# A change to a kernel

A Trainium2 kernel in Tile. Each change is traced through the code before it is run; then its result is given, and at the end why.

## The inputs

From the reference program:

~~~python
D_MODEL = 1024
BATCH = 1
SEQ = 128
DEPTH = 2
DEC_BATCH = 1
DEC_SEQ = 512
PAST_LEN = 128
GRID_W = 64
N_AH_LAYERS = (DEPTH + 1) // 2
N_ML_LAYERS = DEPTH // 2
A_HEADS = 4
A_KV_HEADS = 2
A_GROUP = A_HEADS // A_KV_HEADS
A_HEAD_DIM = 128
A_Q = A_HEADS * A_HEAD_DIM
A_KV = A_KV_HEADS * A_HEAD_DIM
Q_BLOCK = 128
ROPE_THETA = 10000.0
HY_CH = D_MODEL // 2
HY_BANDS = 8
HY_EMB = 1 + 2 * HY_BANDS
HY_W = 64
HY_TARGET = 1e-2
HY_FAST_PCT = 0.3
HY_SLOW_PCT = 1.5
HY_MAX_DECAY = math.log(HY_TARGET) / HY_FAST_PCT
HY_MIN_DECAY = math.log(HY_TARGET) / HY_SLOW_PCT
AH_IN = A_Q + 2 * A_KV + 3 * HY_CH
AH_OUT = A_Q + HY_CH
ML_HEADS = 8
ML_HEAD_DIM = D_MODEL // ML_HEADS
ML_W = ML_HEADS * ML_HEAD_DIM
ML_IN = 4 * ML_W + 4 * ML_HEADS
ML_CHUNK = 64
D_FF = 2816
NORM_EPS = 1e-6
NEG_BIG = -1e30
kernel_name = 'hybrid_diffusion_step'
~~~

The reference program's inputs, by name, type and shape:

~~~text
x_prompt: float32 [1, 128, 1024]
x_sample: float32 [1, 512, 1024]
cache_attn_k: float32 [1, 1, 128, 2, 128]
cache_attn_v: float32 [1, 1, 128, 2, 128]
state_mlstm_C: float32 [1, 1, 2, 8, 128, 128]
state_mlstm_n: float32 [1, 1, 2, 8, 128]
state_mlstm_m: float32 [1, 1, 2, 8]
c: float32 [1, 1024]
c_ctx: float32 [1024]
w_mod: float32 [2, 1024, 6144]
b_mod: float32 [2, 6144]
norm_mix_pre: float32 [2, 1024]
norm_mix_post: float32 [2, 1024]
norm_ffn_pre: float32 [2, 1024]
norm_ffn_post: float32 [2, 1024]
ffn_w_up: float32 [2, 1024, 5632]
ffn_conv_w: float32 [2, 3, 5632]
ffn_conv_b: float32 [2, 5632]
ffn_w_down: float32 [2, 2816, 1024]
ah_w_in: float32 [1, 1024, 2560]
ah_w_out: float32 [1, 1024, 1024]
attn_q_norm: float32 [1, 128]
attn_k_norm: float32 [1, 128]
hy_conv_w: float32 [1, 3, 1536]
hy_conv_b: float32 [1, 1536]
hy_w1: float32 [1, 17, 64]
hy_b1: float32 [1, 64]
hy_w2: float32 [1, 64, 64]
hy_b2: float32 [1, 64]
hy_w3: float32 [1, 64, 1024]
hy_b3: float32 [1, 1024]
hy_sin_freq: float32 [1, 2, 64]
hy_skip: float32 [1, 512]
ml_w_in: float32 [1, 1024, 4128]
ml_b_gates: float32 [1, 32]
ml_conv_w: float32 [1, 3, 2048]
ml_conv_b: float32 [1, 2048]
ml_head_norm: float32 [1, 1024]
ml_w_out: float32 [1, 1024, 1024]
~~~

## The kernel

This version passes the check below. Parts that the changes do not touch are left out, as marked.

~~~python
import math
from contextlib import ExitStack
import numpy as np
import concourse.bass as bass
import concourse.tile as tile
from concourse import mybir
from concourse._compat import with_exitstack
F32 = mybir.dt.float32
FR = mybir.dt.float32r
I32 = mybir.dt.int32
AF = mybir.ActivationFunctionType
ALU = mybir.AluOpType
AX = mybir.AxisListType
P = 128
D = 1024
KT = D // P
LS, LP = 512, 128
# ... lines 18 to 22 left out
HALVES = ((0, 1, 2), (3, 4))
# ... lines 24 to 28 left out
HE = 17
HW = 64
NEG = -1e30
MAGIC = 12582912.0
RSQ = 0x5F3759DF
VEC = {}
_n = 0
for _name, _w in (
    ("g_mix0", 8), ("g_ffn0", 8), ("g_mix1", 8), ("g_ffn1", 8),
    ("fw0", 132), ("fb0", 44), ("fw1", 132), ("fb1", 44),
# ... lines 39 to 45 stand in the diff
NV = _n
def bc(ap, shape):
    return ap.broadcast_to(list(shape))
class Order:
    LAT = 125.0
    def __init__(self):
        self.t = dict.fromkeys(("PE", "DVE", "ACT", "POOL", "SP"), 0.0)
        self.wrote = {}
        self.last = {}
        self.sides = []
        self.ready = set()
        self.cap = {"mm": 3, "aux": 2}
        self.slots = {k: [0.0] * n for k, n in self.cap.items()}
        self.fin = 0.0
        self.cold = 4500.0
        self.after = None
# ... lines 62 to 65 left out
    def blocks(ap):
# ... lines 67 to 69 left out
        for st, n in d[1:]:
            if st > 0:
                hi += st * (n - 1)
            else:
                lo += st * (n - 1)
# ... lines 75 to 83 left out
    def issue(self, eng, cost, outs, ins, lat=0.0):
        t = max(self.t[eng], self.avail(ins) + self.LAT)
        for o in outs + [i for i in ins if str(i.space) == bass.MemoryType.PSUM]:
            x = self.last.get(o.name)
            if x is not None and x[1] != eng:
# ... lines 89 to 102 left out
        for o in list(outs) + list(ins):
            x = self.last.get(o.name)
            if x is None or x[0] < f:
# ... lines 106 to 108 left out
        self.after = self.avail(aps)
    def spawn(self, gen, after=()):
        self.sides.append([max(self.clock, self.avail(after)), gen, ()])
    def when(self, s):
# ... lines 113 to 115 left out
        return s[0] if all(k in self.ready for k in r) else None
    def step(self, s):
# ... lines 118 to 121 left out
        except StopIteration:
            self.sides = [x for x in self.sides if x is not s]
# ... lines 124 to 126 left out
        if self.after is not None:
# ... lines 128 to 130 left out
        elif d is not None:
            s[0] = self.clock + d
        self.fin = keep
    def pump(self):
        while True:
            for s in self.sides:
                w = self.when(s)
                if w is not None and w <= self.clock:
# ... lines 139 to 142 left out
    def first(self):
        return min(((w, n) for n, w in enumerate(map(self.when, self.sides)) if w is not None), default=(None, 0))
    def advance(self):
        w, n = self.first()
        assert w is not None, [(x[1].__name__, x[2]) for x in self.sides]
        self.step(self.sides[n])
    def until(self, t):
        self.pump()
        while True:
            w, n = self.first()
            if w is None or w >= max(t, self.clock):
                return
            self.step(self.sides[n])
    def need(self, keys):
        for k in keys:
            while k not in self.ready:
                self.advance()
    def drain(self):
        while self.sides:
            self.advance()
    def take(self, kind):
        while not self.slots[kind]:
# ... lines 165 to 171 left out
    def gave(self, kind, ap):
        self.slots[kind].append(self.last[ap.name][0])
class Lane:
    def __init__(self, od, engine, key):
        self.od, self.engine, self.key = od, engine, key
# ... lines 177 to 190 left out
    def __getattr__(self, op):
        f = getattr(self.engine, op)
        def call(*args, **kw):
# ... lines 194 to 198 left out
            if op == "dma_start":
# ... lines 200 to 202 left out
                self.od.dma = max(getattr(self.od, "dma", 0.0), self.od.t["SP"], self.od.avail(ins)) + n / 400.0
                f_ = self.od.dma + 2000.0
# ... lines 205 to 217 left out
class Task:
    def __init__(self, run, src=None, prep=None, hold=False, keys=()):
        self.run, self.src, self.prep, self.hold, self.keys = run, src, prep, hold, keys
        self.w = None
class Bunch:
    def __init__(self, nc, od):
        self.tensor = nc.tensor
        self.vector, self.scalar = Lane(od, nc.vector, "DVE"), Lane(od, nc.scalar, "ACT")
        self.gpsimd, self.sync = Lane(od, nc.gpsimd, "POOL"), Lane(od, nc.sync, "SP")
@with_exitstack
def hybrid_step(ctx: ExitStack, tc: tile.TileContext, A: dict, O: dict):
    od = Order()
    nc = Bunch(tc.nc, od)
# ... lines 231 to 236 stand in the diff
    mmp = ctx.enter_context(tc.tile_pool(name="mmp", bufs=3, space=bass.MemoryType.PSUM))
    auxp = ctx.enter_context(tc.tile_pool(name="auxp", bufs=2, space=bass.MemoryType.PSUM))
    def const(shape, name, src=None, dt=F32):
        t = cst.tile(shape, dt, tag=name, name=name)
        if src is not None:
            nc.sync.dma_start(t, src)
        return t
    def page(name, dt=F32):
# ... lines 245 to 252 stand in the diff
        return t
    def aux(name):
        t = auxp.tile([P, 512], F32, tag="aux", name=name)
        od.got("aux", t)
        return t
    def MM(out, lhsT, rhs, start=True, stop=True):
        r = nc.tensor.matmul(out, lhsT, rhs, start=start, stop=stop)
        n = 1
        for d in rhs.shape[1:]:
            n *= d
        t = max(107.0, n / 2.4 + 2.5)
        t = t if rhs.dtype == FR else max(214.0, 4 * n / 2.4 + 5.0)
        od.issue("PE", t, [out], [lhsT, rhs], 100.0)
        LOG.append((r.ins.name, "PE", od.t["PE"]))
    def TR(out, in_, idn=None):
        r = nc.tensor.transpose(out, in_, ident if idn is None else idn)
# ... lines 269 to 272 left out
    ones = const([P, P], "ones")
    nc.vector.memset(ones, 1.0)
    def V(name, i=0, n=1, p0=0, p1=P):
        o = VEC[name][0]
        return vec[p0:p1, o + i : o + i + n]
    def split(h, l, src):
        nc.scalar.copy(h, src)
        nc.vector.tensor_tensor(l, src, h.bitcast(F32), op=ALU.subtract)
    def rsqrt(ss, n, scale, name, eps=EPS):
        v, y, a = small(name + "v", n), small(name + "y", n), small(name + "a", n)
# ... lines 283 to 285 left out
        for _ in range(3):
# ... lines 287 to 291 left out
    def mm3(out, lhs, rhs, first=True, last=True):
        for q, (a, b) in enumerate(SPLIT3):
            MM(out, lhs[a], rhs[b], first and q == 0, last and q == 2)
    PARTS = ((0, CUT, P), (CUT, T, 512))
    def fm_part(ps, w, act, part):
        c0, c1, o = PARTS[part]
        for k in range(KT):
            if k % 2 == 0:
                od.until(od.avail([x[:, k * P : (k + 2) * P] for x in w] + [x[:, c0:c1] for x in act[k] + act[k + 1]]))
            mm3(ps[:, o : o + c1 - c0], [x[:, k * P : (k + 1) * P] for x in w],
                [x[:, c0:c1] for x in act[k]], k == 0, k == KT - 1)
            if k % 2:
                yield
    def fm_task(src, act, name, evac, needs=()):
        def run(w):
            od.need(needs)
            od.take("mm")
            ps = mm(name)
            yield from fm_part(ps, w, act, 0)
            yield from fm_part(ps, w, act, 1)
            evac(ps[:, P : P + T])
            od.gave("mm", ps)
        return Task(run, src)
    def fm_head(specs, act, needs_a, needs_b):
        st = [None] * len(specs)
        def early(n):
            def run(w):
                od.need(needs_a)
                od.take("mm")
                st[n] = (mm(specs[n][1]), w)
                yield from fm_part(st[n][0], w, act, 0)
            return Task(run, specs[n][0], hold=True)
        def late(n):
            def run(_):
                od.need(needs_b)
                ps, w = st[n]
                yield from fm_part(ps, w, act, 1)
                specs[n][2](ps[:, P : P + T])
                od.gave("mm", ps)
                release()
            return Task(run)
        return [early(n) for n in range(len(specs))] + [late(n) for n in range(len(specs))]
    def tm_tasks(lhs, src, nk, tiles, name, finish, prep=None, needs=lambda k: (), single=False):
        pss = {}
        def make(k):
            def run(w):
                od.need(needs(k))
                for i in tiles:
                    if k == 0:
                        od.take("mm")
                        pss[i] = mm(f"{name}_{i}")
                    a = lhs(k, i)
                    od.until(od.avail(list(w) + list(a)))
                    for q, (x, y) in enumerate(SPLIT3):
                        for n in range(2):
                            s = slice(n * 512, n * 512 + 512)
                            MM(pss[i][:, s], a[x], w[y][:, s], k == 0 and q == 0, k == nk - 1 and q == 2)
                    if k == nk - 1 and single:
                        finish(pss[i], i)
                    yield
                if k == nk - 1 and not single:
                    finish(dict(pss), tiles)
            return Task(run, src(k), prep=None if prep is None else (lambda: prep(k)), keys=needs(k))
        return [make(k) for k in range(nk)]
    def conv(ps, wname, bname, m, nm, name):
        z = page(name)
        w = lambda t: V(wname, t * nm + m)
        nc.scalar.activation(z[:, 0:T], ps, AF.Identity, bias=V(bname, m), scale=w(1))
# ... lines 360 to 362 left out
            nc.vector.scalar_tensor_tensor(
                z[:, a : b - 1], ps[:, a + 1 : b], w(2), z[:, a : b - 1], op0=ALU.mult, op1=ALU.add)
        return z
    cs = const([P, KT, 4], "cs", dt=FR)
    sc = const([P, 16], "sc")
    nc.scalar.activation(sc, V("c", 0, 16), AF.Tanh, scale=0.5)
    nc.vector.scalar_tensor_tensor(sc, sc, 1.0, V("c", 0, 16), op0=ALU.add, op1=ALU.mult)
# ... lines 370 to 439 stand in the diff
        n = len(tiles)
        ss = small(name + "ss", n)
        xn = {}
        for j, i in enumerate(tiles):
            xn[i] = row(f"{name}n{i}") if junk is None else junk
            nc.scalar.activation(xn[i], xs[i], AF.Square, accum_out=ss[:, j : j + 1])
            if junk is not None:
                xn[i] = xs[i]
        yield
        r = rsqrt(ss, n, 1.0 / D, name)
        for j, i in enumerate(tiles):
            if j % 2:
                nc.vector.tensor_scalar(xn[i], xs[i], r[:, j : j + 1], None, op0=ALU.mult)
            else:
                nc.scalar.mul(xn[i], xs[i], r[:, j : j + 1])
        yield [("mod", l, s), ("mod", l, s + 1)]
        sh, gs = mods[l, s], mods[l, s + 1]
        for i in tiles:
            g = 0 if i < 4 else 1
            tk = slice(i * P, (i + 1) * P)
            od.side_after(xn[i])
            for b in range(2):
                yield "aux"
                ps = aux(f"{name}t{i}{b}")
# ... lines 464 to 467 left out
                for q in range(4):
                    k = 4 * b + q
                    t = slice(q * P, (q + 1) * P)
                    nc.vector.tensor_scalar(y[:, t], ps[:, t], gs[:, k, g : g + 1], sh[:, k, g : g + 1],
                                            op0=ALU.mult, op1=ALU.add)
                od.gave("aux", ps)
                for q in range(4):
                    k = 4 * b + q
                    split(act[k][0][:, tk], act[k][1][:, tk], y[:, q * P : (q + 1) * P])
                yield 0
            od.ready.add((key, l, i))
    def boundary(pss, tiles, l, s, xs, nxt, name, key):
        n = len(tiles)
        ss = small(name + "ss", n)
        t = {}
        for j, i in enumerate(tiles):
            t[i] = row(f"{name}t{i}")
            nc.scalar.activation(t[i], pss[i], AF.Square, accum_out=ss[:, j : j + 1])
            if xs[i] is None:
                xs[i] = row(f"x{i}")
                nc.sync.dma_start(xs[i], A["x"][i * P : (i + 1) * P, :])
        yield
        r = rsqrt(ss, n, 1.0 / D, name)
        yield [("mod", l, s)]
        for j, i in enumerate(tiles):
            nc.vector.scalar_tensor_tensor(t[i], pss[i], r[:, j : j + 1], mods[l, s, 0 if i < 4 else 1],
                                           op0=ALU.mult, op1=ALU.mult)
            od.gave("mm", pss[i])
        for i in tiles:
            nc.vector.tensor_tensor(xs[i], xs[i], t[i], op=ALU.add)
            if nxt is None:
                nc.sync.dma_start(O["y"][i * P : (i + 1) * P, :], xs[i])
        if nxt is None:
            return
        yield
        yield from pre_norm(xs, tiles, l + (s == 5), 3 if s == 2 else 0, nxt, name + "n", key)
# ... lines 504 to 508 left out
    def sin_arg(ps, fname, bname, name):
        x = page(name + "x")[:HW, :T]
        k = page(name + "k")[:HW, :T]
        nc.vector.tensor_scalar(x, ps, V(bname, 0, 1, 0, HW), V(fname, 0, 1, 0, HW), op0=ALU.add, op1=ALU.mult)
# ... lines 513 to 518 left out
    def block(b):
        if b == 4:
            return slice(LS, T)
        t0 = (b // 2) + 2 * P * (b % 2)
        return slice(t0, t0 + 2 * P - 1, 2)
    hy = {}
    def forward(ft, src_c, src_s, cols, C, S, name):
        n = cols.stop - cols.start
        for comp, src, dst in ((0, src_c, C), (1, src_s, S)):
            yield "mm"
            ps = mm(f"{name}f{comp}")
            for par in range(2):
                for q in range(2):
                    o = (par * 2 + comp) * 256 + ft * P
                    MM(ps[:, par * 512 : par * 512 + n], hy["dft"][q][:, o : o + P],
                       src[par * 2 + q][:, cols], q == 0, q == 1)
            t = page(f"{name}o{comp}")[:, 0:n]
            nc.scalar.copy(t, ps[:, 512 : 512 + n])
# ... lines 537 to 541 left out
            od.gave("mm", ps)
            yield
    def filters():
        z, w, w3 = hy["z"], hy["w"], hy["w3"]
        src, wt = z[:HE], w[:HE, 0:HW]
        for n, (fn, bn) in enumerate((("hf0", "hb1"), ("hf1", "hb2"))):
            yield "mm"
            ps = mm(f"hyp{n}")
            MM(ps[:HW, 0:512], wt, src[:, 0:512])
            MM(ps[:HW, 512:T], wt, src[:, 512:T])
            x = sin_arg(ps[:HW, 0:T], fn, bn, f"hys{n}")
            od.gave("mm", ps)
            h = page(f"hyh{n}")
            nc.scalar.activation(h[:HW, :T], x, AF.Sin)
            src, wt = h[:HW], w[:HW, HW : 2 * HW]
# ... lines 557 to 559 left out
        c = slice(0, HC)
        for b in range(5):
            yield "mm"
            ps = mm(f"hyf{b}")
            for n in range(2):
                MM(ps[:, n * 512 : n * 512 + 512], h[: HW + 1, block(b)], w3[: HW + 1, n * 512 : n * 512 + 512])
# ... lines 566 to 569 left out
            nc.scalar.copy(fb[:, c], ps[:, 512:1024])
            nc.vector.tensor_tensor(s_[:, c], ps[:, 0:512], fb[:, c], op=ALU.add)
            nc.vector.tensor_tensor(d_[:, c], ps[:, 0:512], fb[:, c], op=ALU.subtract)
            od.gave("mm", ps)
# ... lines 574 to 579 left out
        yield act_keys("am", 0, range(NTT))
        G = []
        for ft in range(2):
            gc, gs = row(f"gc{ft}"), row(f"gs{ft}")
            yield from forward(ft, hs, hd, c, gc, gs, f"g{ft}")
            G.append((gc, gs))
        gp = row("gp")
        yield "mm"
        ps = mm("gpp")
        for q, s_ in enumerate((hs[4], hd[4])):
            MM(ps[:, q * 512 : q * 512 + 512], hy["dfp"][:, q * P : (q + 1) * P], s_[:, c])
        nc.scalar.copy(gp, ps)
        od.gave("mm", ps)
        hy["G"], hy["gp"] = G, gp
        od.ready.add("G")
    vx, vt, yv, mix = {}, {}, {}, {}
    def gated_value(i, z1, zv):
# ... lines 597 to 606 left out
        for b in range(5):
            nc.scalar.copy(vt[b][:, i * P : (i + 1) * P], ps[:, b * P : (b + 1) * P])
        od.gave("mm", ps)
        od.ready.add(("vt", i))
    def load_idft():
        hy["dfi"] = [row(f"dfi{q}") for q in range(2)]
# ... lines 613 to 616 left out
    def inverse(i, ab, yp):
        ch = slice(i * P, (i + 1) * P)
        cl = (i % 2) * P
        ps = mm(f"iy{i}")
        for par in range(2):
            for n, (ft, comp) in enumerate(((0, 0), (0, 1), (1, 0), (1, 1))):
                o = (par * 2 + comp) * 256
                MM(ps[:, par * 256 : par * 256 + 256],
                   ab[par * 2 + comp][:, ft * 256 + cl : ft * 256 + cl + P],
                   hy["dfi"][ft][:, o : o + 256], n == 0, n == 3)
        for q in range(2):
            MM(ps[:, 512:T], yp[q][:, ch], hy["dip"][:, q * P : (q + 1) * P], q == 0, q == 1)
        ys = vx[i][:, 0:LS].rearrange("p (t a) -> p t a", a=2)
        nc.vector.scalar_tensor_tensor(ys, ys, V("hskip", i), ps[:, 0:LS].rearrange("p (a t) -> p t a", a=2),
                                       op0=ALU.mult, op1=ALU.add)
        nc.vector.scalar_tensor_tensor(vx[i][:, LS:T], vx[i][:, LS:T], V("hskip", i), ps[:, LS:T],
                                       op0=ALU.mult, op1=ALU.add)
        od.gave("mm", ps)
        od.ready.add(("y", i))
    def long_conv():
        yield ["G"]
        G, gp = hy["G"], hy["gp"]
        yield "mm"
        ps = mm("vpp")
        for q in range(2):
            MM(ps[:, q * 512 : q * 512 + 512], hy["dfp"][:, q * P : (q + 1) * P], vt[4][:, 0:HC])
        vp = row("vpc")
        nc.scalar.copy(vp, ps)
        od.gave("mm", ps)
# ... lines 646 to 653 left out
        for hf in range(2):
            cols = slice(hf * 256, hf * 256 + 256)
            ab = [page(f"ab{hf}{q}")[:, 0:512] for q in range(4)]
            for ft in range(2):
                C, S = page(f"vc{ft}{hf}")[:, 0:512], page(f"vs{ft}{hf}")[:, 0:512]
                yield from forward(ft, vt, vt, cols, C, S, f"v{ft}{hf}")
                two = lambda x: x.rearrange("p (a b) -> p a b", a=2)
                gc, gs = (two(x)[:, :, cols] for x in G[ft])
# ... lines 662 to 668 left out
                a, b = slice(0, 256), slice(256, 512)
                o = slice(ft * 256, ft * 256 + 256)
# ... lines 671 to 682 left out
    def hy_out(i, z):
        yield [("y", i)]
        nc.gpsimd.tensor_tensor(vx[i][:, 0:T], z[:, 0:T], vx[i][:, 0:T], op=ALU.mult)
        mix[4 + i] = vx[i]
        od.ready.add(("mix", 4 + i))
    at = {}
    def attn_setup():
        at["rope"] = page("rope")[:, 0:512].rearrange("p (i a b) -> p i a b", i=4, a=2)
        nc.sync.dma_start(at["rope"], A["rope"])
        at["qkg"] = row("qkg")[:, 0:768].rearrange("p (a b) -> p a b", a=6)
# ... lines 693 to 698 left out
    def qkv_evac(ps, i):
        nc.scalar.copy(at["v"][i], ps[:, 768:1024])
        six = lambda x: x.rearrange("p (a b) -> p a b", a=6)
        sq = row(f"qsq{i}")
        n3 = six(sq[:, 0:768])
        nc.scalar.activation(sq[:, 0:768], ps[:, 0:768], AF.Square)
        ss = small(f"qss{i}", 6)
        nc.vector.tensor_reduce(ss, n3, axis=AX.X, op=ALU.add)
        r = rsqrt(ss, 6, 1.0 / DH, f"qn{i}")
        nc.vector.tensor_tensor(n3, six(ps[:, 0:768]), bc(r.unsqueeze(2), [P, 6, P]), op=ALU.mult)
        if i == 4:
            nc.sync.dma_start(O["new_v"], at["v"][i])
        od.gave("mm", ps)
# ... lines 712 to 715 left out
        else:
            t = six(page(f"qrt{i}")[:, 0:384])
            u = six(page(f"qru{i}")[:, 0:384])
            c = bc(at["rope"][:, i, 0, :].unsqueeze(1), [P, 6, 64])
            s = bc(at["rope"][:, i, 1, :].unsqueeze(1), [P, 6, 64])
# ... lines 721 to 729 left out
        tk = slice(i * P, (i + 1) * P)
        for g in range(2):
            yield "aux"
            pt = aux(f"qkt{i}{g}")
            for a in range(3):
                TR(pt[:, a * P : (a + 1) * P], n3[:, 3 * g + a, :])
            for a in range(3):
                nc.scalar.copy(at["T"][3 * g + a][:, tk], pt[:, a * P : (a + 1) * P])
            od.gave("aux", pt)
            yield
        od.ready.add(("qk", i))
    scale = DH ** -0.5
    def scores(kv, i, a):
        h, nm = 2 * kv + a, f"{2 * kv + a}{i}"
        tk = slice(i * P, (i + 1) * P)
# ... lines 745 to 747 left out
        if i < 4:
            MM(ps[:, 0:512], q, k[:, 0:LS])
            MM(ps[:, 512:640], q, at["kc"][:, kv * P : (kv + 1) * P])
        else:
            MM(ps[:, 0:P], q, k[:, LS:T])
        s = ps[:, 0 : nk * P]
        mx, su, rr = small(f"mx{nm}", 1), small(f"su{nm}", 1), small(f"rr{nm}", 1)
# ... lines 755 to 757 left out
        nc.scalar.activation(p, s, AF.Exp, bias=mx, scale=scale, accum_out=su)
        od.gave("mm", ps)
        return p, su, rr
    def attend():
        units = [(kv, i, a) for kv in range(2) for i in range(NTT) for a in range(2)]
        pth, seen = {}, {}
        def transposed(u, p):
            kv, i, a = u
            nk = 5 if i < 4 else 1
            pt = mm(f"pt{kv}{i}{a}")
            for b in range(nk):
                TR(pt[:, b * P : (b + 1) * P], p[:, b * P : (b + 1) * P])
            pth[u] = page(f"pt{kv}{i}{a}")
            nc.scalar.copy(pth[u][:, 0 : nk * P], pt[:, 0 : nk * P])
            od.gave("mm", pt)
        def values(u):
            kv, i, a = u
            nk = 5 if i < 4 else 1
            h, tk = 2 * kv + a, slice(i * P, (i + 1) * P)
# ... lines 777 to 784 left out
            od.gave("aux", po)
            seen[h] = seen.get(h, 0) + 1
            if seen[h] == NTT:
                od.ready.add(("mix", h))
        def unit(u):
# ... lines 790 to 801 left out
            yield "aux"
            values(u)
        for u in units:
            od.spawn(unit(u))
    def out_proj(mix, wname, order, l, nxt, xs, halves, name):
        r = []
        key = lambda k: ("mix", l, order[k]) if l else ("mix", order[k])
        cur = {}
        for half in halves:
            c0, c1 = half[0] * P, half[-1] * P + P
            def prep(k, c0=c0, c1=c1, name=name):
                hh, hl = page(f"{name}h{k}{c0}", FR), page(f"{name}l{k}{c0}", FR)
                split(hh[:, 0 : c1 - c0], hl[:, 0 : c1 - c0], mix[order[k]][:, c0:c1])
                cur[c0, k] = hh, hl
            r += tm_tasks(
                lambda k, i, c0=c0: [x[:, i * P - c0 : i * P - c0 + P] for x in cur[c0, k]],
                lambda k: A[wname][order[k] * P : (order[k] + 1) * P, :], KT, half, f"{name}{half[0]}",
                lambda ps, t: od.spawn(boundary(ps, t, l, 2, xs, nxt(), f"{name}p{t[0]}", "af")),
                prep=prep, needs=lambda k, n=len(half): [key(q) for q in range(KT)] if n == 3 else [key(k)])
        return r
    def act_keys(tag, l, tiles):
        return [(tag, l, i) for i in tiles]
    def up_specs(l, act, hid):
        specs = []
        st = {}
        def gate(j):
            def f(ps):
                g = conv(ps, f"fw{l}", f"fb{l}", j, 2 * NJ, f"zg{l}{j}")
                nc.scalar.activation(g[:, 0:T], g[:, 0:T], AF.Gelu)
                st[j] = g
            return f
        def value(j):
            def f(ps):
                v = conv(ps, f"fw{l}", f"fb{l}", NJ + j, 2 * NJ, f"zu{l}{j}")
                hid[j] = page(f"hid{l}{j}")
                nc.gpsimd.tensor_tensor(hid[j][:, 0:T], st.pop(j)[:, 0:T], v[:, 0:T], op=ALU.mult)
            return f
        for j in range(NJ):
            specs.append((A["w_up"][l, j], f"g{l}{j}", gate(j)))
            specs.append((A["w_up"][l, NJ + j], f"u{l}{j}", value(j)))
        return specs
    def weave(tasks, extra, start):
        out = list(tasks[:start])
        rest = tasks[start:]
        n = 0
        for q, t in enumerate(rest):
            out.append(t)
            while n < len(extra) and n * len(rest) < (q + 1) * len(extra):
                out.append(extra[n])
                n += 1
        return out + extra[n:]
    NPRE = 3
    def ffn(l, act, nxt, xs, extra):
        hid, cur = {}, {}
        specs = up_specs(l, act, hid)
        ka, kb = act_keys("af", l, HALVES[0]), act_keys("af", l, HALVES[1])
        ts = fm_head(specs[:NPRE], act, ka, kb)
        ts += [fm_task(s, act, n, f) for s, n, f in specs[NPRE:]]
        ts = weave(ts, extra, 2 * NPRE)
        for half in HALVES:
            c0, c1 = half[0] * P, half[-1] * P + P
            def prep(k, c0=c0, c1=c1):
                hh, hl = page(f"hh{l}{k}{c0}", FR), page(f"hl{l}{k}{c0}", FR)
                split(hh[:, 0 : c1 - c0], hl[:, 0 : c1 - c0], hid[k][:, c0:c1])
                cur[c0, k] = hh, hl
            ts += tm_tasks(
                lambda k, i, c0=c0: [x[:, i * P - c0 : i * P - c0 + P] for x in cur[c0, k]],
                lambda k: A["w_down"][l, k * P : (k + 1) * P, :], NJ, half, f"dn{l}{half[0]}",
                lambda ps, t: od.spawn(boundary(ps, t, l, 5, xs, nxt and nxt(), f"f{l}p{t[0]}", "am")),
                prep=prep)
        return ts
    class Lazy:
        def __init__(self, name):
            self.name, self.t = name, None
        def __call__(self):
            if self.t is None:
# ... lines 878 to 885 left out
    def gates(pg):
        gi, gf = page("gi")[:R, :T], page("gf")[:R, :T]
        nc.scalar.activation(gi, pg[0:R], AF.Identity, bias=V("gb", 0, 1, 0, R))
        nc.scalar.activation(gf, pg[64 : 64 + R], AF.Identity, bias=V("gb", 0, 1, 64, 64 + R))
        od.spawn(gate_chain(gi, gf))
    def gate_chain(gi, gf):
# ... lines 892 to 897 left out
        mp, dm, ws = small("mp", 5)[:R], small("dm", 5)[:R], small("ws", 5)[:R]
# ... lines 899 to 902 left out
        nc.scalar.activation(t1, t1, AF.Ln, bias=1.0)
        yield
        nc.vector.scalar_tensor_tensor(lf, gf, 0.0, t1, op0=ALU.min, op1=ALU.subtract)
        f8, b8 = slice(0, 8), slice(32, 40)
        for rows, d in ((f8, lambda ap: ap), (b8, lambda ap: ap[:, ::-1])):
            nc.vector.tensor_tensor_scan(d(b_[rows]), d(cm[rows]), d(lf[rows]), 0.0, ALU.mult, ALU.add)
            nc.vector.tensor_tensor_scan(d(m_[rows, 0:LS]), d(lf[rows, 0:LS]), d(gi[rows, 0:LS]),
                                         V("m0", 0, 1, rows.start, rows.stop), ALU.add, ALU.max)
# ... lines 911 to 915 left out
        nc.vector.tensor_copy(mp[f8, 0:1], V("m0", 0, 1, 0, 8))
        nc.vector.tensor_copy(mp[f8, 1:4], m_[f8, 127:384:128])
        nc.vector.tensor_copy(mp[b8, 3:4], V("m0", 0, 1, 32, 40))
# ... lines 919 to 927 left out
        nc.vector.tensor_tensor(c5(wi), c5(ng), bc(mp.unsqueeze(2), [R, 5, P]), op=ALU.add)
        nc.vector.tensor_tensor(c5(wt), c5(aa), bc(dm.unsqueeze(2), [R, 5, P]), op=ALU.add)
# ... lines 930 to 936 left out
        mhl = page("mhl", FR)[:104, :T]
        nc.gpsimd.memset(mhl.bitcast(F32), 0.0)
        nc.scalar.copy(mhl[0:R], ng)
        nc.vector.tensor_tensor(mhl[64:104], ng, mhl[0:R].bitcast(F32), op=ALU.subtract)
        sel = cst.tile([104, R], FR, tag="sel", name="sel")
        nc.scalar.copy(sel, V("idst", 0, 40, 0, 104))
        wsd = page("wsd")[:R, 0:80].rearrange("p (d h c) -> p d h c", d=2, h=8)
        for d in range(2):
            nc.vector.tensor_tensor(wsd[:, d], bc(ident[:R, 32 * d : 32 * d + 8].unsqueeze(2), [R, 8, 5]),
                                    bc(ws.unsqueeze(1), [R, 8, 5]), op=ALU.mult)
        yield
        col = row("col")[:, 0:800].rearrange("p (c q g) -> p c q g", c=5, q=4)
        for cc in ((0, 1, 2), (3, 4)):
            yield "aux"
            ps = aux(f"colp{cc[0]}")
            for c in cc:
                for q, src in enumerate((aa, wi, em, wt)):
                    o = (c - cc[0]) * 160 + q * R
                    TR(ps[:, o : o + R], src[:, c * P : (c + 1) * P], ident[:R, :R])
            nc.scalar.copy(col[:, cc[0] : cc[-1] + 1],
                           ps[:, 0 : 160 * len(cc)].rearrange("p (c q g) -> p c q g", c=len(cc), q=4))
            od.gave("aux", ps)
            yield
        yield "aux"
        ps = aux("wsp")
        MM(ps[:, 0:80], ones[:R, :], wsd.rearrange("p d h c -> p (d h c)"))
        wsb = cst.tile([P, 2, 8, 5], F32, tag="wsb", name="wsb")
        nc.scalar.copy(wsb.rearrange("p d h c -> p (d h c)"), ps[:, 0:80])
        od.gave("aux", ps)
        ml.update(mhl=mhl, sel=sel, col=col, wsb=wsb)
        od.ready.add("gates")
    mix1 = {}
    hp = {}
    def head_specs(h):
# ... lines 971 to 978 left out
        def value(ps):
            v = page(f"mvs{h}")
            nc.scalar.copy(v[:, 0:T], ps)
            hp[h, "v"] = v
        def ogate(ps):
# ... lines 984 to 986 left out
            od.spawn(head_mix(h), [o[:, 0:T]])
# ... lines 988 to 991 left out
    def head_mix(h):
# ... lines 993 to 1000 left out
        nc.scalar.copy(v1[:, :, 0:P], c5(ps[:, 0:T]))
        od.gave("mm", ps)
# ... lines 1003 to 1009 left out
        for d in range(2):
            t = page(f"kw{h}{d}")
            nc.vector.tensor_tensor(c5(t[:, 0:T]), c5(ps[:, 0:T]),
                                    bc(col[:, :, 3, 32 * d + h].unsqueeze(2), [P, 5, P]), op=ALU.mult)
            kw.append(t)
        od.gave("mm", ps)
# ... lines 1016 to 1018 left out
        for c in range(5):
            s = slice(c * P, (c + 1) * P)
            MM(ps[:, s], k[:, s], q[:, s])
        ssb = page(f"ss{h}")
        nc.scalar.activation(ssb[:, 0:T], ps[:, 0:T], AF.Copy, scale=0.25 * kscale)
        od.gave("mm", ps)
        yield
        ww = []
        for d in range(2):
# ... lines 1028 to 1030 left out
            lhs = bc(sel[:, g : g + 1], [104, P])
            MM(mb[:, 0:LS], lhs, mhl[:, 0:LS])
            MM(mb[:, LS:T], lhs, mhl[:, LS:T])
            w = page(f"w{h}{d}")
            for c in range(5):
                s = slice(c * P, (c + 1) * P)
                nc.vector.scalar_tensor_tensor(w[:, s], mb[:, s], col[:, c, 0, g : g + 1], msk[:, d, :],
                                               op0=ALU.add, op1=ALU.add)
            od.gave("mm", mb)
# ... lines 1040 to 1044 left out
        for d in range(2):
# ... lines 1046 to 1049 left out
            yield "aux"
            pd = aux(f"dl{nm}")
            for n in range(3):
                c = seq[n]
                MM(pd[:, n * 129 : n * 129 + 129], kw[d][:, c * P : (c + 1) * P], v1[:, c, :])
# ... lines 1055 to 1058 left out
            od.gave("aux", pd)
            yield "aux"
            pc = aux(f"pc{nm}")
            MM(pc[:, 0:P], v1[:, 4, 0:P], kw[d][:, LS:T])
            MM(pc[:, P : P + 1], kw[d][:, LS:T], v1[:, 4, P : P + 1])
            co = page(f"co{nm}")
            nc.scalar.copy(co[:, 0:P], pc[:, 0:P])
            nc.sync.dma_start(O["new_C"][d, h], co[:, 0:P])
            nc.vector.tensor_copy(ml["n"][:, 8 * d + h : 8 * d + h + 1], pc[:, P : P + 1])
            od.gave("aux", pc)
# ... lines 1069 to 1073 left out
            for c in range(4):
                MM(t4[:, c, 0:129], q[:, c * P : (c + 1) * P], cb[:, c, :])
            nc.vector.tensor_tensor(nu[:, 0:4, :], t4[:, :, 0:129],
                                    bc(col[:, 0:4, 1, g].unsqueeze(2), [P, 4, 129]), op=ALU.mult)
            od.gave("mm", ps)
# ... lines 1079 to 1082 left out
            for c in range(4):
                MM(i4[:, c, 0:129], w[:, c * P : (c + 1) * P], v1[:, c, :])
            yield "aux"
            pin = aux(f"pi{nm}")
            MM(pin[:, 0:129], w[:, LS:T], v1[:, 4, :])
            nc.vector.tensor_tensor(nu[:, 0:4, :], nu[:, 0:4, :], i4[:, :, 0:129], op=ALU.add)
            nc.scalar.copy(nu[:, 4, :], pin[:, 0:129])
            od.gave("mm", ps)
            od.gave("aux", pin)
            dn = small(f"dn{nm}", 5)
# ... lines 1093 to 1096 left out
            if d == 0:
                nc.vector.tensor_tensor(c5(hs[:, 0:T]), nu[:, :, 0:P], bc(dn.unsqueeze(2), [P, 5, P]), op=ALU.mult)
            else:
                nc.vector.tensor_tensor(nu[:, :, 0:P], nu[:, :, 0:P], bc(dn.unsqueeze(2), [P, 5, P]), op=ALU.mult)
# ... lines 1101 to 1103 left out
        ss = small(f"hss{h}", 5)
        sq = page(f"hsq{h}")
        for c in range(5):
            s = slice(c * P, (c + 1) * P)
# ... lines 1108 to 1111 left out
        nc.vector.tensor_tensor(c5(hs[:, 0:T]), c5(hs[:, 0:T]), bc(r.unsqueeze(2), [P, 5, P]), op=ALU.mult)
        yield
        yield "mm"
        ps = mm(f"hT{h}")
        for c in range(5):
            TR(ps[:, c * P : (c + 1) * P], hs[:, c * P : (c + 1) * P])
        nc.vector.scalar_tensor_tensor(o[:, 0:T], ps[:, 0:T], V("mnorm", h), o[:, 0:T], op0=ALU.mult, op1=ALU.mult)
        od.gave("mm", ps)
        mix1[h] = o
# ... lines 1121 to 1127 stand in the diff
            z = conv(ps, "hw", "hb", m, 12, f"zh{m}")
            zz[m] = z
            if m >= 8:
                od.spawn(gated_value(m - 8, zz.pop(m - 4), zz.pop(m)))
                if m == 11:
                    od.spawn(hyena_rest())
            elif m < 4:
                od.spawn(hy_out(m, zz.pop(m)))
        return (A["w_u"][m], f"u{m}", f)
    def hyena_rest():
# ... lines 1138 to 1166 stand in the diff
        ml["n"] = const([P, 16], "ntile")
        yield
    tasks.append(Task(consts1))
    hsp = [x for h in range(NMH) for x in head_specs(h)]
    hsp = [(A["w_gate"], "gates", gates)] + hsp
# ... lines 1172 to 1181 stand in the diff
    def fin_n(_):
        nc.sync.dma_start(O["new_n"], ml["n"])
        yield
    tasks.append(Task(fin_n))
    tasks += ffn(1, act3, None, xs, mod_tasks(1, 5))
    wt_tasks = [t for t in tasks if t.src is not None]
    state = {"dma": 0, "split": 0, "live": 0}
    AHEAD, BUFS = 2, 3
# ... lines 1190 to 1217 stand in the diff
        prefetch()
    state["cur"] = 0
    hy["z"], hy["w"], hy["w3"] = page("hyz"), page("hyw"), row("hyw3")
    nc.sync.dma_start(hy["z"][:HE, :T], A["hy_z"])
    nc.sync.dma_start(hy["w"][:HE, 0:HW], A["hy_w1"])
    nc.sync.dma_start(hy["w"][:HW, HW : 2 * HW], A["hy_w2"])
    nc.sync.dma_start(hy["w3"][: HW + 1, :], A["hy_w3"])
    issue(3)
    hy["dft"] = [row(f"dft{q}") for q in range(2)]
    hy["dfp"] = page("dftp")
    od.spawn(filters())
# ... lines 1229 to 1233 left out
    def prologue_x():
        junk = row("junk")
        x = [row(f"xa{i}") for i in range(NTT)]
        for i in range(NTT):
            nc.sync.dma_start(x[i], A["x"][i * P : (i + 1) * P, :])
        od.spawn(pre_norm(x, list(range(NTT)), 0, 0, act0(), "pn0", "am", junk), x)
    od.spawn(load_filters())
    prologue_x()
    for t in tasks:
# ... lines 1243 to 1248 stand in the diff
            release()
    od.drain()
def _consts():
    f64 = np.float64
    out = {"ident": np.eye(P, dtype=np.float32)}
    def parts(n, t, f, sc=1.0):
        a = 2.0 * np.pi * (f[:, None] + 0.5) * t[None, :] / n
        return np.cos(a) * sc, np.sin(a) * sc
# ... lines 1257 to 1289 left out
    row = np.repeat(np.arange(LS // 64), 64).astype(np.float32)
    colp = np.tile(np.arange(64), LS // 64).astype(np.float32)
    inv = (np.float32(10000.0) ** (-np.arange(32, dtype=np.float32) / np.float32(32))).astype(np.float32)
    ang = np.concatenate([row[:, None] * inv, colp[:, None] * inv], -1).astype(np.float32).astype(f64)
    rope = np.stack([np.cos(ang), np.sin(ang)], 1)
    out["rope"] = rope.reshape(4, P, 2, 64).transpose(1, 0, 2, 3)
    cm = np.ones((40, T))
# ... lines 1297 to 1304 left out
    return {k: np.ascontiguousarray(v.astype(np.float32)) for k, v in out.items()}
def _layout(i):
    f = np.float32
    A = _consts()
    A["x"] = np.concatenate([i["x_sample"][0], i["x_prompt"][0]], 0)
    def tiles(w):
        k, m = w.shape
        return np.ascontiguousarray(w.reshape(k // P, P, m // P, P).transpose(2, 1, 0, 3)).reshape(m // P, P, k)
# ... lines 1313 to 1320 stand in the diff
    A["w_out1"] = i["ml_w_out"][0]
    A["w_up"] = np.stack([tiles(i["ffn_w_up"][l]) for l in range(2)])
    A["w_down"] = i["ffn_w_down"]
    ml = i["ml_w_in"][0]
    A["w_ml"] = tiles(ml[:, : 4 * D])
    gate = np.zeros((D, P), f)
    gb = np.zeros((P, 1), f)
    for q in range(4):
        gate[:, 32 * q : 32 * q + 8] = ml[:, 4 * D + 8 * q : 4 * D + 8 * q + 8]
        gb[32 * q : 32 * q + 8, 0] = i["ml_b_gates"][0][8 * q : 8 * q + 8]
    A["w_gate"] = tiles(gate)[0]
    A["hy_w1"], A["hy_w2"] = i["hy_w1"][0], i["hy_w2"][0]
    A["hy_w3"] = np.concatenate([i["hy_w3"][0], i["hy_b3"]], 0)
    A["qk_gain"] = np.broadcast_to(
# ... lines 1335 to 1342 left out
    def put(name, a):
        vec[: a.shape[0], VEC[name][0] : VEC[name][1]] = a
    for l in range(2):
        put(f"g_mix{l}", cols(i["norm_mix_pre"][l]))
        put(f"g_ffn{l}", cols(i["norm_ffn_pre"][l]))
        put(f"fw{l}", cols(i["ffn_conv_w"][l].reshape(-1)))
        put(f"fb{l}", cols(i["ffn_conv_b"][l]))
    put("hw", cols(i["hy_conv_w"][0].reshape(-1)))
    put("hb", cols(i["hy_conv_b"][0]))
    put("hskip", cols(i["hy_skip"][0]))
    put("mw", cols(i["ml_conv_w"][0].reshape(-1)))
    put("mb", cols(i["ml_conv_b"][0]))
    put("mnorm", cols(i["ml_head_norm"][0]))
    put("gb", gb)
    m0 = np.zeros((40, 1), f)
    m0[0:8, 0], m0[32:40, 0] = i["state_mlstm_m"][0, 0, 0], i["state_mlstm_m"][0, 0, 1]
    put("m0", m0)
    put("c", np.stack([cols(i["c"][0]), cols(i["c_ctx"])], 2).reshape(P, 16))
    put("hf0", i["hy_sin_freq"][0, 0][:, None])
    put("hf1", i["hy_sin_freq"][0, 1][:, None])
    put("hb1", i["hy_b1"][0][:, None])
    put("hb2", i["hy_b2"][0][:, None])
    ids = np.zeros((P, 40), f)
    ids[0:40] = np.eye(40)
    ids[64:104] = np.eye(40)
    put("idst", ids)
    comb = np.zeros((5, 2), f)
# ... lines 1370 to 1375 stand in the diff
    "y": (T, D), "new_k": (P, 256), "new_v": (P, 256),
    "new_C": (2, 8, P, P), "new_n": (P, 16), "new_m": (16, 1),
}
def kernel(**inputs):
    import concourse.bacc as bacc
    from concourse.bass_utils import run_bass_kernel_spmd
    arrays = _layout({k: np.asarray(v) for k, v in inputs.items()})
    nc = bacc.Bacc("TRN2", target_bir_lowering=False, num_devices=1)
    A = {k: nc.dram_tensor(f"in_{k}", a.shape, mybir.dt.from_np(a.dtype), kind="ExternalInput").ap()
         for k, a in arrays.items()}
# ... lines 1386 to 1390 left out
    return (
        y[LS:].reshape(1, LP, D),
        y[:LS].reshape(1, LS, D),
# ... lines 1394 to 1399 left out
~~~

## The check

Each version is built for the chip and then run in the instruction-level simulator with its race detector on. The run must end, and the outputs must be finite and agree with the reference within bounds. A version can fail by a data race, a semaphore race, a deadlock, NaN or inf, wrong values, a read of memory that it has not written, or a refusal by the build. The simulator fills memory that was never written with NaN and refuses most reads of bytes that still belong to an earlier tile. Tile gives a tile its slot at its first write; tiles of one tag take their slots in the order in which the code first writes them, while other ready work may be reordered; a deadlock over slots is found when the kernel is built.

## Change 1, to the kernel above

~~~diff
--- before.py
+++ after.py
@@ -39,7 +39,7 @@
     ("hw", 36), ("hb", 12), ("hskip", 4),
     ("mw", 48), ("mb", 16), ("mnorm", 8), ("gb", 1), ("m0", 1),
     ("c", 16), ("hf0", 1), ("hb1", 1), ("hf1", 1), ("hb2", 1),
-    ("idst", 40), ("comb", 2),
+    ("idst", 40), ("comb", 2), ("bm0", 48), ("bm1", 48),
 ):
     VEC[_name] = (_n, _n + _w)
     _n += _w
@@ -231,6 +231,7 @@
     ctx.enter_context(tc.manual_schedule())
     cst = ctx.enter_context(tc.tile_pool(name="cst", bufs=1))
     wp = ctx.enter_context(tc.tile_pool(name="wp", bufs=3))
+    rw = ctx.enter_context(tc.tile_pool(name="rw", bufs=4))
     rp = ctx.enter_context(tc.tile_pool(name="rp", bufs=11))
     pp = ctx.enter_context(tc.tile_pool(name="pp", bufs=45))
     sp = ctx.enter_context(tc.tile_pool(name="sp", bufs=24))
@@ -245,8 +246,8 @@
         return pp.tile([P, 648], dt, tag="pg", name=name)
     def row(name, dt=F32):
         return rp.tile([P, D], dt, tag="row", name=name)
-    def small(name, n=64, dt=F32):
-        return sp.tile([P, 64], dt, tag="sm", name=name)[:, :n]
+    def small(name, n, dt=F32):
+        return sp.tile([P, 8], dt, tag="sm", name=name)[:, :n]
     def mm(name):
         t = mmp.tile([P, 1024], F32, tag="mm", name=name)
         od.got("mm", t)
@@ -370,70 +371,97 @@
     nc.vector.tensor_scalar(sc, sc, 0.5, None, op0=ALU.mult)
     split(cs[:, :, 0:4:2], cs[:, :, 1:4:2], sc.rearrange("p (k s) -> p k s", s=2))
     mods = {}
-    def mod_gate(l, s, r):
-        for g in range(2):
-            t = row(f"gw{l}{s}{g}")
-            for n in range(2):
-                c = slice(n * 512, n * 512 + 512)
-                yield "aux"
-                pb = aux(f"modb{l}{s}{g}{n}")
-                MM(pb, bc(V("comb", g, 1, 0, 5), [5, P]), r[0:5, c])
-                nc.scalar.copy(t[:, c], pb)
-                od.gave("aux", pb)
-                yield
-            mods[l, s, g] = t
-        od.ready.add(("mod", l, s))
-    def mod_finish(l, s, r, later):
-        if s in (2, 5):
-            post = row(f"modn{l}{s}")
-            nc.sync.dma_start(post[0:5, :], A["post_mix" if s == 2 else "post_ffn"][l])
-            nc.vector.tensor_tensor(r[0:5, :], r[0:5, :], post[0:5, :], op=ALU.mult)
-            yield
-            if later:
-                mods[l, s] = r
-                od.ready.add(("modr", l, s))
-            else:
-                yield from mod_gate(l, s, r)
-            return
-        yield
-        yield "aux"
-        pt = aux(f"modt{l}{s}")
-        for k in range(KT):
-            MM(pt[:, 2 * k : 2 * k + 2], r[0:5, k * P : (k + 1) * P], V("comb", 0, 2, 0, 5))
+    def mod_shift(l, s, pt, bias):
         m = const([P, KT, 2], f"mod_{l}{s}")
         pt3 = pt[:, 0:16].rearrange("p (k s) -> p k s", s=2)
+        if bias:
+            nc.vector.tensor_tensor(m, pt3, bc(V(f"bm{l}", 8 * s, 8).unsqueeze(2), [P, KT, 2]), op=ALU.add)
+        src = m if bias else pt3
         if s in (1, 4):
             g = V(("g_mix" if s == 1 else "g_ffn") + str(l), 0, 8).unsqueeze(2)
-            nc.vector.scalar_tensor_tensor(m, pt3, 1.0, bc(g, [P, KT, 2]), op0=ALU.add, op1=ALU.mult)
-        else:
+            nc.vector.scalar_tensor_tensor(m, src, 1.0, bc(g, [P, KT, 2]), op0=ALU.add, op1=ALU.mult)
+        elif not bias:
             nc.vector.tensor_copy(m, pt3)
         od.gave("aux", pt)
         mods[l, s] = m
         od.ready.add(("mod", l, s))
-    def mod_tasks(l, s, later=False):
+    def mod_early(l, s):
         st = {}
+        def finish():
+            r = st["r"]
+            yield
+            yield "aux"
+            pt = aux(f"modt{l}{s}")
+            for k in range(KT):
+                MM(pt[:, 2 * k : 2 * k + 2], r[0:5, k * P : (k + 1) * P], V("comb", 0, 2, 0, 5))
+            mod_shift(l, s, pt, False)
         def make(n, k):
             def run(w):
                 if k == 0:
                     od.take("aux")
                     st["acc"] = aux(f"mod{l}{s}{n}")
+                acc = st["acc"]
                 od.until(od.avail(w))
                 for j in range(2):
                     for q in range(2):
-                        MM(st["acc"][0:4, :], cs[:, 2 * k + j, :], w[q][:, j * 512 : j * 512 + 512],
+                        MM(acc[0:4, :], cs[:, 2 * k + j, :], w[q][:, j * 512 : j * 512 + 512],
                            k == 0 and j == 0 and q == 0, k == 3 and j == 1 and q == 1)
                 if k == 3:
                     if n == 0:
                         st["r"] = row(f"modr{l}{s}")
                         nc.sync.dma_start(st["r"][4:5, :], A["b_mod"][l : l + 1, s * D : (s + 1) * D])
-                    nc.scalar.copy(st["r"][0:4, n * 512 : n * 512 + 512], st["acc"][0:4, :])
-                    od.gave("aux", st["acc"])
+                    nc.scalar.copy(st["r"][0:4, n * 512 : n * 512 + 512], acc[0:4, :])
+                    od.gave("aux", acc)
                     if n == 1:
-                        od.spawn(mod_finish(l, s, st["r"], later))
+                        od.spawn(finish())
                 yield
             src = A["w_mod"][l, k * 256 : (k + 1) * 256, s * D + n * 512 : s * D + n * 512 + 512]
             return Task(run, src.rearrange("(j p) c -> p j c", p=P))
         return [make(n, k) for n in range(2) for k in range(4)]
+    def mod_tasks(l, s, keys=()):
+        acc = []
+        def finish():
+            yield
+            if s not in (2, 5):
+                yield "aux"
+                pt = aux(f"modt{l}{s}")
+                for k in range(KT):
+                    for g in range(2):
+                        MM(pt[:, 2 * k + g : 2 * k + g + 1], acc[g][:, k * P : (k + 1) * P], ones[:, 0:1])
+                mod_shift(l, s, pt, True)
+                return
+            gain = row(f"modn{l}{s}")
+            src = A["post_mix" if s == 2 else "post_ffn"][l : l + 1, :]
+            nc.sync.dma_start(gain, src.broadcast_to([P, D]))
+            for g in range(2):
+                t = row(f"gate{l}{s}{g}")
+                nc.sync.dma_start(t[0:1, :], A["b_mod"][l : l + 1, s * D : (s + 1) * D])
+                for n in range(2):
+                    c = slice(n * 512, n * 512 + 512)
+                    yield "aux"
+                    pb = aux(f"modb{l}{s}{g}{n}")
+                    MM(pb, ones, acc[g][:, c], True, False)
+                    MM(pb, ones[0:1, :], t[0:1, c], False, True)
+                    nc.vector.tensor_tensor(t[:, c], pb, gain[:, c], op=ALU.mult)
+                    od.gave("aux", pb)
+                mods[l, s, g] = t
+            od.ready.add(("mod", l, s))
+        def make(k):
+            def go(w):
+                if k == 0:
+                    od.need(keys)
+                    acc.extend(row(f"acc{l}{s}{g}") for g in range(2))
+                    nc.vector.tensor_scalar(acc[0], w, sc[:, 0:1], None, op0=ALU.mult)
+                    nc.scalar.mul(acc[1], w, sc[:, 1:2])
+                else:
+                    c = sc[:, 2 * k : 2 * k + 2]
+                    nc.vector.scalar_tensor_tensor(acc[0], w, c[:, 0:1], acc[0], op0=ALU.mult, op1=ALU.add)
+                    nc.scalar.mul(w, w, c[:, 1:2])
+                    nc.gpsimd.tensor_tensor(acc[1], acc[1], w, op=ALU.add)
+                if k == KT - 1:
+                    od.spawn(finish(), acc)
+            return Task(None, A["w_mod"][l, k * P : (k + 1) * P, s * D : (s + 1) * D], prep=go, keys=keys)
+        return [make(k) for k in range(KT)]
     def new_act(name):
         return [(page(f"{name}h{k}", FR), page(f"{name}l{k}", FR)) for k in range(KT)]
     def pre_norm(xs, tiles, l, s, act, name, key, junk=None):
@@ -1121,7 +1149,7 @@
         od.ready.add(("mix", 1, h))
     tasks = []
     act0 = Lazy("a0")
-    tasks += mod_tasks(0, 0) + mod_tasks(0, 1)
+    tasks += mod_early(0, 0) + mod_early(0, 1)
     zz = {}
     def u_spec(m):
         def f(ps):
@@ -1138,29 +1166,28 @@
         yield [("vt", i) for i in range(4)]
         yield from long_conv()
     ms = [x for i in range(4) for x in (4 + i, 8 + i)]
-    k0, k1 = ["G"] + act_keys("am", 0, HALVES[0]), act_keys("am", 0, HALVES[1])
+    k0, k1 = act_keys("am", 0, HALVES[0]), act_keys("am", 0, HALVES[1])
     tasks += fm_head([u_spec(m) for m in ms[:NPRE]], act0, k0, k1)
-    tasks += [fm_task(*u_spec(m)[:1], act0, *u_spec(m)[1:]) for m in ms[NPRE:] + [0, 1, 2, 3]]
+    tasks += [fm_task(*u_spec(m)[:1], act0, *u_spec(m)[1:]) for m in ms[NPRE:]]
     qs = []
     for half in ((0, 1), (2, 3), (4,)):
         qs.append(tm_tasks(lambda k, i: [x[:, i * P : (i + 1) * P] for x in act0[k]],
                            lambda k: A["w_in0"][k * P : (k + 1) * P, 0:D], KT, half, f"qkv{half[0]}",
                            lambda ps, i: od.spawn(qkv_evac(ps, i)), single=True))
     def begin_attn(_):
-        od.need([("mix", i) for i in range(4, 8)])
         attn_setup()
         yield
     def spawn_attn(_):
         attend()
         yield
-    md = [t for s in (2, 3, 4) for t in mod_tasks(0, s)]
-    tasks += qs[0][:-1] + [Task(begin_attn)] + qs[0][-1:] + qs[1] + weave(qs[2], md[:12], 0)
-    tasks += [Task(spawn_attn)] + md[12:]
+    md = mod_tasks(0, 3) + mod_tasks(0, 4) + mod_tasks(0, 2, [("y", i) for i in range(4)])
+    x0 = [fm_task(*u_spec(m)[:1], act0, *u_spec(m)[1:]) for m in range(4)]
+    tasks += [Task(begin_attn)] + qs[0] + qs[1] + qs[2] + [Task(spawn_attn)] + weave(x0, md, 0)
     xs = [None] * NTT
     act1 = Lazy("a1")
     tasks += out_proj(mix, "w_out0", [4, 5, 6, 7, 0, 1, 2, 3], 0, act1, xs, HALVES, "o0")
     act2 = Lazy("a2")
-    md = [t for l, s in ((0, 5), (1, 0), (1, 1), (1, 2), (1, 3), (1, 4)) for t in mod_tasks(l, s, (l, s) == (1, 2))]
+    md = [t for l, s in ((0, 5), (1, 0), (1, 1)) for t in mod_tasks(l, s)]
     tasks += ffn(0, act1, act2, xs, md)
     def consts1(_):
         ml["msk"] = const([P, 2, P], "msk", A["tmask"])
@@ -1172,10 +1199,8 @@
     ka, kb = act_keys("am", 1, HALVES[0]), act_keys("am", 1, HALVES[1])
     ts = fm_head(hsp[:NPRE], act2, ka, kb)
     ts += [fm_task(s, act2, n, f) for s, n, f in hsp[NPRE:]]
-    def gate_bc(_):
-        od.spawn(mod_gate(1, 2, mods[1, 2]))
-        yield
-    ts.insert(12, Task(gate_bc))
+    md = [t for s in (2, 3, 4) for t in mod_tasks(1, s)]
+    ts = weave(ts, md, 8)
     tasks += ts
     act3 = Lazy("a3")
     tasks += out_proj(mix1, "w_out1", list(range(8)), 1, act3, xs, ((0, 1), (2,), (3, 4)), "o1")
@@ -1190,28 +1215,31 @@
     def issue(n):
         while state["dma"] < min(n, len(wt_tasks)):
             t = wt_tasks[state["dma"]]
-            t.raw = wp.tile([P, 1024], F32, tag="raw", name=f"wr{state['dma']}")
+            t.raw = rw.tile([P, 1024], F32, tag="raw", name=f"wr{state['dma']}")
             three = len(t.src.shape) == 3
             nc.sync.dma_start(t.raw.rearrange("p (j c) -> p j c", j=2) if three else t.raw, t.src)
             state["dma"] += 1
     def prefetch():
         n = state["cur"]
-        while state["split"] < min(n + 1 + AHEAD, len(wt_tasks)) and state["live"] < BUFS:
+        while state["split"] < len(wt_tasks) and state["live"] < BUFS:
             q = state["split"]
-            if q == n:
-                od.need(wt_tasks[q].keys)
-            elif not all(k in od.ready for k in wt_tasks[q].keys):
+            t = wt_tasks[q]
+            if q <= n:
+                od.need(t.keys)
+            elif not all(k in od.ready for k in t.keys):
                 return
             issue(q + 1)
-            t = wt_tasks[q]
-            h = wp.tile([P, 1024], FR, tag="wh", name=f"wh{q}")
-            l = wp.tile([P, 1024], FR, tag="wl", name=f"wl{q}")
-            split(h, l, t.raw)
-            t.w = (h, l)
-            if t.prep is not None:
-                t.prep()
+            if t.run is None:
+                t.prep(t.raw)
+            else:
+                h = wp.tile([P, 1024], FR, tag="wh", name=f"wh{q}")
+                l = wp.tile([P, 1024], FR, tag="wl", name=f"wl{q}")
+                split(h, l, t.raw)
+                t.w = (h, l)
+                if t.prep is not None:
+                    t.prep()
+                state["live"] += 1
             state["split"] += 1
-            state["live"] += 1
             issue(state["split"] + 3)
     def release():
         state["live"] -= 1
@@ -1243,6 +1271,8 @@
         if t.src is not None:
             state["cur"] = wt_tasks.index(t)
         prefetch()
+        if t.run is None:
+            continue
         for _ in t.run(t.w):
             od.pump()
         if t.src is not None and not t.hold:
@@ -1313,8 +1343,7 @@
     def cols(v):
         return v.reshape(-1, P).T
     A["w_mod"], A["b_mod"] = i["w_mod"], i["b_mod"]
-    A["post_mix"] = np.repeat(i["norm_mix_post"][:, None], 5, 1)
-    A["post_ffn"] = np.repeat(i["norm_ffn_post"][:, None], 5, 1)
+    A["post_mix"], A["post_ffn"] = i["norm_mix_post"], i["norm_ffn_post"]
     A["w_in0"] = i["ah_w_in"][0]
     A["w_u"] = tiles(i["ah_w_in"][0][:, D:])
     A["w_out0"] = i["ah_w_out"][0]
@@ -1370,6 +1399,8 @@
     comb[[0, 1, 4], 0] = 1.0
     comb[[2, 3, 4], 1] = 1.0
     put("comb", comb)
+    for l in range(2):
+        put(f"bm{l}", cols(i["b_mod"][l]))
     A["vec"] = vec
     return {k: np.ascontiguousarray(v) for k, v in A.items()}
 _OUTS = {
~~~

### Trace

1. Hunks in order.
- `VEC` gains `bm0` and `bm1`, 48 columns each.
- A new pool `rw` with bufs=4 takes the `raw` tag out of `wp`. `small` shrinks to 8 columns and loses its default n.
- `mod_gate` and `mod_finish` go. `mod_shift`, `mod_early` (the matmul path) and a new `mod_tasks` (row accumulators on DVE, ACT and POOL) come in.
- `tasks` starts with `mod_early(0,0)` and `mod_early(0,1)`.
- `k0` loses `"G"`, `begin_attn` loses its `od.need` of the mixes, and u specs 0..3 move behind the qkv tasks, woven with modulation tasks.
- The layer 1 modulations 2, 3 and 4 move into the mLSTM list, and `gate_bc` goes.
- `issue` and `prefetch` handle tasks with `run is None`, and the main loop skips them.
- `post_mix` and `post_ffn` lose their repeat, and `bm` is filled.

2. Space. Before, `wp` held 3 tags x 3 x 4096 = 36864 bytes, `sp` 24 x 256 = 6144, and `vec` 572 x 4 = 2288. After, `wp` holds 24576, `rw` 16384, `sp` 24 x 32 = 768, and `vec` 668 x 4 = 2672. The two sums are 45296 and 44400, so the total falls by 896 bytes. The row pool (45056) and page pool (116640) are unchanged, and eight `mod_` constants exist either way. The total shrinks, so space cannot be what fails.

3. `small` at 8 columns. The largest printed n is 6 (`qss`), the others are 1, 5 or the tile count, and `rsqrt` passes n on. Every printed call gives n; calls in left-out lines cannot be seen.

4. Scalars of the new path. `sc` comes from `V("c",0,16)`, laid out by `np.stack([...],2).reshape(P,16)`, so column 2k+g is block k, condition g. Trip k=0 uses `sc[:,0:1]` and `sc[:,1:2]`. Trip 3 uses columns 6 and 7, trip 7 columns 14 and 15. `sc` gets its factor 0.5 before any of this. The source rows k*P..k*P+P of `w_mod` match block k. The values are consistent.

5. Is each operand legal? `nc.gpsimd.tensor_tensor(acc[1], acc[1], w)` has SBUF operands only. `nc.scalar.mul(w, w, ...)` overwrites the raw tile that the DVE also reads; the DVE read is written first in the code, and Tile tracks that order. `tensor_tensor(t[:, c], pb, gain[:, c])` has one PSUM input. In `mod_shift` one input is `pt3` in PSUM and the other is `vec`, and the following op reads `m` in SBUF. All are fp32, so nothing is refused here.

6. Partition sums. `MM(pt[:, 2k+g], acc[g][:, kP:(k+1)P], ones[:,0:1])` yields a [128,1] column holding the sum over the contraction rows. Each matmul has start=True in one bank. The Trainium skill's PSUM page says `first_mm` clears bits and not data, and nothing accumulates later, so earlier columns stay. `bm{l}` at 8*s+k is b_mod[s*D+k*128+p], the right feature. For s=1 and 4 the result is (sum + bias + 1) * g, as before.

7. Gate path. `MM(pb, ones, acc[g][:, c], True, False)` is followed by `MM(pb, ones[0:1,:], t[0:1,c], False, True)` over the same 512 columns, one bank. Row 0 of `t` holds the bias from the DMA. For n=0 the multiply overwrites columns 0..511 of `t`, and n=1 reads 512..1023, still bias. `gain` is filled on all 128 rows by a broadcast source, and a repeated source is allowed. So `t` = (sum + bias) * gain, which `boundary` expects in `mods[l,s,g]`.

8. Does the prefetch always reach the current task? A skipped task leaves `live` alone. When the main loop gets to index n with split <= n, all earlier non-held weights are released. The held ones are the three of `fm_head`, and their late tasks come before the woven items (start 6 and 8). So the loop can advance, and `t.w` is set.

9. Raw tiles. After split becomes q+1, `issue(split+3)` loads indices through q+3. With four bufs the newest needs one earlier raw tile freed, and the readers of q-1 were emitted by then. At the start `issue(3)` fills three. Source shapes are [128,1024] for the new tasks and three-dimensional for `mod_early`, matching the `three` test.

10. Keys. `mod_tasks(0,2)` waits for `("y", i)`, set in `inverse`. That needs `long_conv`, fed by u specs 4..11 and by G, none of which waits for modulation (0,2). These tasks sit behind u specs that free their mm slots, so `od.need` can advance the side work. `hy_out` waits for y and is spawned by specs 0..3, which precede `out_proj`. There is no cycle in the keys.

11. Row slots (11) with hyena and attention overlapping. `long_conv` holds G (4), `dft` (2) and `dfi` (2), with `qkg` added: 9. Two `qsq` rows make 11. `gp` and `vpc` are used only before the half loop. Accumulators (0,3) and (0,4) would be 4 more if hyena were still open. They are prefetched near the end of the qkv tasks, roughly 50 us of matmul after `begin_attn`, while the convolution needs some 30 us and is stepped as soon as it is ready. It fits if the convolution ends first; nothing printed enforces that.

12. Row slots in ffn(0). `xs` 5, acc(0,5) 2, gain 1, gate0 1: 9. With acc(1,0) it is 11. When gate1 comes, all readers of acc(0,5)[0] have been emitted, so it stays at 11. Later 5 + gates 2 + acc(1,0) 2 + acc(1,1) 2 = 11. That is exact.

13. Row slots in the mLSTM list. `xs` 5, `col` 1, acc(1,2) 2, gain 1, gates 2: 11 at the peak, with acc(1,2)[0] then finished. If acc(1,3) were first written before that finish were fully emitted, 12 would be wanted, and an in-order ACT could block. Between the eighth task of (1,2) and the first of (1,3) there is about one weight task with eight pump points. The finish needs four aux steps. Likewise 5 + 1 + 2 + 2 + 2 = 12 appears if the one-step finish of (1,3) lags behind acc(1,4). This depends on the modelled clock and cannot be settled by hand.

14. Pages (45). With `"G"` gone, `act0` 16, hs/hd 10, vx and vt 9 and conv pages can be live together: about 40. The page kinds of several tiles are in left-out lines, so the count stays open.

15. Weighing. Arithmetic, layouts, operand rules, PSUM flags, prefetch order and key order all close. The open risk is a slot deadlock in `row` or `page`, possible but not certain on the printed lines. The riskiest new access is the first write of `acc{l}{s}{g}` in the mLSTM list. It rests on `od.spawn(finish(), acc)` being stepped in time. The forecast is a pass with limited confidence, and a deadlock as the alternative.

Verdict before the run: it passes the check (chance of passing: 60 in 100).

### Result

The version deadlocked.

~~~text
DeadlockException: Deadlock detected!
Tile gate120_9013 (needed by I-9014, InstDMACopy from kernel.py::194) is waiting for a slot of tag 'row' of pool 'rp' (bufs=11); all of that tag's slots are held by acc120_8315, acc121_8316, acc130_8958, acc131_8959, col_8827, modn12_9011, x0_3268, x1_3272, x2_3276, x3_3601, x4_3605.
If the tiles on a line above must be live at the same time, raise bufs= for their tag or give some of them another tag.
  line 1418, in kernel: with tile.TileContext(nc) as tc:
~~~

## Trying a fix

Step 13 found this fault. The message's eleven holders are `x0` to `x4`, `col`, `modn12` and both accumulators each of (1,2) and (1,3); `gate120` is the twelfth row. Prefetch needs a key that holds each modulation back until its predecessor's `finish` is emitted.

~~~diff
--- before.py
+++ after.py
@@ -1200,5 +1200,5 @@
     ts = fm_head(hsp[:NPRE], act2, ka, kb)
     ts += [fm_task(s, act2, n, f) for s, n, f in hsp[NPRE:]]
-    md = [t for s in (2, 3, 4) for t in mod_tasks(1, s)]
+    md = [t for s in (2, 3, 4) for t in mod_tasks(1, s, [("mod", 1, s - 1)])]
     ts = weave(ts, md, 8)
     tasks += ts
~~~

Each accumulator pair is now first written after the previous `finish` has emitted its last reads. The peaks become 10 rows for (1,2), and 5 + 1 + 2 + 2 = 10 for (1,3) and (1,4). The keys follow list order, so no cycle appears, and `od.need` is called with no main-task PSUM slot held. The later emission may shift page or row use, and the simulator has yet to run, so values or a page count may still fail. Chance of passing: 76 in 100.

The patched version passed the check.

The run confirms that eleven row slots suffice once the keys order the modulations; the patched version was not run on a chip. The patch cures the fault for the check. It gives up the overlap of one modulation's finish with the next one's accumulators, and a key not yet ready also holds back the prefetch of later weights. The keys on (1,2) and (1,4) were not tested alone. The list `((0, 5), (1, 0), (1, 1))` still has no such key.

## Why change 1 failed

The rule that decides the case stands in the text of the check: a tile gets its slot at its first write, and a deadlock over slots is found when the kernel is built. The DMA into `t[0:1, :]` is such a first write, and the bias matmul `MM(pb, ones[0:1, :], t[0:1, c], False, True)` reads it; under `tc.manual_schedule()` the later matmuls that read `acc[g]` stand behind that one, so the last readers, which would free a slot, come after the blocked write.

Before the change the accumulation ran in an `aux` PSUM tile, behind `od.take("aux")`, and each modulation kept one row `st["r"]` instead of two accumulators. Its tasks also counted in `state["live"]`, which bounded how far prefetch ran ahead.

On a chip. The build stops while the instructions are being ordered, so no program exists and nothing reaches a chip.

The trace in hindsight. Step 13 found the right place and then did not act on it. It named the case in which 12 rows would be wanted, left it to the modelled clock, and step 15 still forecast a pass. What was assumed is that "eight pump points" suffice. `od.pump()` steps a side only when its time has come, and `od.spawn(finish(), acc)` sets that time no earlier than the accumulators are available. No printed line made the next pair wait for the earlier `finish()`.

Step 13 also suspected that an in-order ACT could block; the blocked instruction is a DMA. Its "11 at the peak" for (1,2) alone counts both gates and both accumulators, but the readers of `acc[0]` come before the second gate's first write, so that peak is 10. Its second case, gates (1,2) with the accumulators of (1,3) and (1,4), is closed in the patched version by the key on (1,4). Step 11's overlap, which nothing printed enforces, stands unchanged there, and that version passes.

To carry over. When a change makes prefetched tasks allocate pool tiles whose release depends on a separately scheduled finish, count the slots with the next group's tiles already written. If that total (here 5+1+2+2 = 10) plus the tiles that the finish must write before it frees one (here gain and first gate, 2) exceeds `bufs`, a deadlock can follow unless a line orders the two.
